# A change to a kernel

A Trainium2 kernel in raw Bass. Each change is traced through the code before it is run; then its result is given, and at the end why.

## The inputs

From the reference program:

~~~python
D_MODEL = 1024
BATCH = 1
SEQ = 1024
DEPTH = 1
D_MIX = D_MODEL
N_BRANCH = 3
LRU_HEADS = 4
LRU_BLOCK = D_MIX // LRU_HEADS
LRU_CONV_WIDTH = 4
LRU_C = 8.0
HGRN_HEADS = 8
HGRN_DK = D_MIX // HGRN_HEADS
HGRN_DV = D_MIX // HGRN_HEADS
HGRN_CHUNK = 64
GATE_CLIP = 30.0
CONF_WIDTH = 31
MEM_LEN = 256
XA_HEADS = 4
XA_HEAD_DIM = D_MODEL // XA_HEADS
D_FF = 4 * D_MODEL
EPS = 1e-6
IN_SPLIT_SIZES = (D_MIX, D_MIX,
                  D_MIX, D_MIX, D_MIX, D_MIX,
                  D_MIX, D_MIX,
                  N_BRANCH * D_MODEL)
N_IN = sum(IN_SPLIT_SIZES)
kernel_name = "hybrid_rglru_hgrn2_conformer_block"
~~~

The reference program's inputs, by name, type and shape:

~~~text
x: float32 [1, 1024, 1024]
mem: float32 [1, 256, 1024]
hgrn_lower_bounds: float32 [1, 1024]
norm_pre_mix: float32 [1, 1024]
norm_post_mix: float32 [1, 1024]
w_in: float32 [1, 1024, 11264]
lru_conv_w: float32 [1, 4, 1024]
lru_conv_b: float32 [1, 1024]
lru_wx: float32 [1, 4, 256, 256]
lru_bx: float32 [1, 1024]
lru_wa: float32 [1, 4, 256, 256]
lru_ba: float32 [1, 1024]
lru_lambda: float32 [1, 1024]
hgrn_norm_g: float32 [1, 128]
conf_dw_w: float32 [1, 31, 1024]
conf_dw_b: float32 [1, 1024]
conf_ln_g: float32 [1, 1024]
conf_ln_b: float32 [1, 1024]
w_branch: float32 [1, 3, 1024, 1024]
w_mix_out: float32 [1, 1024, 1024]
norm_pre_xa: float32 [1, 1024]
norm_post_xa: float32 [1, 1024]
mem_norm_g: float32 [1, 1024]
xa_wq: float32 [1, 1024, 1024]
xa_wkv: float32 [1, 1024, 2048]
xa_wo: float32 [1, 1024, 1024]
norm_pre_mlp: float32 [1, 1024]
norm_post_mlp: float32 [1, 1024]
mlp_w1: float32 [1, 1024, 4096]
mlp_w2: float32 [1, 4096, 1024]
~~~

## The kernel

This version passes the check below. Parts that the changes do not touch are left out, as marked.

~~~python
from contextlib import ExitStack
import concourse.bass as bass
from concourse import mybir
F32 = mybir.dt.float32
F32R = mybir.dt.float32r
U8 = mybir.dt.uint8
ACT = mybir.ActivationFunctionType
ALU = mybir.AluOpType
AX_X = mybir.AxisListType.X
P = 128
D = 1024
T = 1024
M = 256
KB = D // P
HALF = T // 2
QUARTER = HALF // 2
KEPT = KB // 2
CHUNK = 128
NCH = T // CHUNK
LEVELS = 7
TIME_ORDER = (0, 1, 2, 3, 7, 6, 5, 4)
CW, LW = 31, 4
FFB = 4
EPS = 1e-6
# ... lines 25 to 28 left out
XA_SCALE = float(D // XA_HEADS) ** -0.5
MT = M // P
ST = HALF // P
(G_PRE_MIX, G_POST_MIX, G_PRE_XA, G_POST_XA, G_PRE_MLP, G_POST_MLP, G_MEM, HLB, LRU_B, LRU_BX,
# ... lines 33 to 35 left out
NP = CONF_W + CW
# ... lines 37 to 60 left out
class Steps:
    def __init__(self, eng, sem):
        self.eng, self.sem, self.base, self.k = eng, sem, 0, 0
    def at(self, ins):
        ins.then_inc(self.sem, 1)
        self.k += 1
        return self.base + self.k
    def wait(self, value):
        self.eng.wait_ge(self.sem, value)
    def loop(self, per, start=0):
        self.per, self.start, self.before = per, start, self.base + self.k
# ... lines 72 to 82 left out
def build(nc, xT, memT, wall, lru_gates, params, masks, ident_in, out):
    with ExitStack() as ctx:
        def sem(name):
            return ctx.enter_context(nc.semaphore(name))
        def sems(name, n=2):
            return [sem(f"{name}{i}") for i in range(n)]
        origin = -(-nc.sbuf_base // 64) * 64
        def at(name, offset, shape, dt=F32):
            return nc.alloc_sbuf_tensor_at(name, shape, dt, offset=origin + offset)
        ROW = T * 4
        HROW = HALF * 4
        ident = at("ident", 0, [P, P])
        ones = at("ones", 512, [P, P], F32R)
        par = at("par", 1472, [P, KB, NP])
# ... lines 97 to 105 left out
        HT = WGT + 6 * ROW
# ... lines 107 to 109 left out
        CONV = HT + 16 * ROW
# ... lines 111 to 119 left out
        ARENA = CONV + 2 * UB + 7 * ROW
        kv_sb = [at(f"kv{i}", CONV + 2 * i * ROW, s, F32R) for i, s in
                 enumerate(([P, KB, M], [P, KB, M], [P, MT, D], [P, MT, D]))]
# ... lines 123 to 128 left out
        xx = [at(f"xx{h}", CONV + h * 4 * ROW, [P, KB, HALF]) for h in range(2)]
# ... lines 130 to 179 left out
        xs_end = at("xs_end", HT, [P, 4, 2, HALF])
        xs_of = (xs_mix, xs_mix, xs_xa, xs_xa, xs_xa, xs_end)
        nacc = [at(f"nacc{h}", ARENA + 18 * ROW + h * HROW, [P, HALF]) for h in range(2)]
        rn = [at(f"rn{h}", ARENA + 19 * ROW + h * HROW, [P, HALF]) for h in range(2)]
# ... lines 184 to 187 left out
        vh, vl = (at(f"v_{s}", HT + (4 + 2 * i) * ROW, [P, MT, D], F32R) for i, s in enumerate(("hi", "lo")))
# ... lines 189 to 191 left out
        keep_hi, keep_lo = (at(f"keep_{s}", ARENA + i * KEPT * ROW, [P, KEPT, KB, P], F32R) for i, s in enumerate(("hi", "lo")))
        ps = [ctx.enter_context(nc.psum_tensor(f"ps{u}", [P, T], F32)) for u in range(2)]
        xa = ctx.enter_context(nc.psum_tensor("xa", [P, T], F32))
# ... lines 195 to 197 left out
        def key_bank(n):
            return ps[n % 2][:, n // 2 % 2 * HALF:n // 2 % 2 * HALF + M]
        def score_bank(st):
            return (xb[:, 0:M], xb[:, HALF:HALF + M], ps[0][:, 0:M], ps[1][:, 0:M])[st]
        def value_bank(i, dt):
            return ps[dt][:, HALF:] if i < 2 * XA_HEADS - 1 else xb[:, dt * HALF:(dt + 1) * HALF]
        stat = [xa[:, h * HALF:(h + 1) * HALF] for h in range(2)]
        def half_bank(u, r):
            return ps[u][:, r * HALF:(r + 1) * HALF]
# ... lines 207 to 214 left out
        x_d = dram("x_d", [D, T])
# ... lines 216 to 220 left out
        def quarter(q):
            return slice(q * QUARTER, (q + 1) * QUARTER)
        def end_pair(m0, q, t):
            return m0 + t // 2 + (2 * q if t >= KEPT else 0)
        def end_squares(q, t):
            return KB + t + 1 + (KEPT * q if t >= KEPT else 0)
        def end_sums(q, t):
            return KB - 2 + t + (3 * q if t >= KEPT else 0)
        def pc(c, j):
            return par[:, bass.ds(c, 1), j]
# ... lines 231 to 233 left out
        par_in, ident_loaded, mask_in, mem_in = sem("par_in"), sem("ident_loaded"), sem("mask_in"), sems("mem_in")
# ... lines 235 to 237 left out
        k_scaled = sem("k_scaled")
        w_split = sem("w_split")
        w_high = sem("w_high")
        mm_done = sem("mm_done")
        evac = sems("evac")
        dve_step, act_step = sem("dve_step"), sem("act_step")
        exps_ready = sem("exps_ready")
        consts_ready = sem("consts_ready")
        mem_sq_done, mem_acc_done, mem_stat, mem_rt = sem("mem_sq_done"), sem("mem_acc_done"), sem("mem_stat"), sem("mem_rt")
        mem_scaled, mem_normed = sem("mem_scaled"), sem("mem_normed")
        kv_hi_done, keys_stored, kv_stored, cmu_clear = sem("kv_hi_done"), sem("keys_stored"), sem("kv_stored"), sem("cmu_clear")
        xsq_done, xacc_done, x_stat, x_rt = sem("xsq_done"), sem("xacc_done"), sem("x_stat"), sem("x_rt")
        h_normed, h_hi_done, h_split = sem("h_normed"), sem("h_hi_done"), sem("h_split")
        conv_done, conv_stored, glu_stored, glu_loaded = sem("conv_done"), sem("conv_stored"), sem("glu_stored"), sems("glu_loaded")
        lg_loaded, lg_split, xc_ready, xc_hi_done, lru_split = (sem(s) for s in ("lg_loaded", "lg_split", "xc_ready", "xc_hi_done", "lru_split"))
        lmm_done, lgate_done, la_ready, ldec_done, lm_ready, lmult_done, ylru_ready = (
            sem(s) for s in ("lmm_done", "lgate_done", "la_ready", "ldec_done", "lm_ready", "lmult_done", "ylru_ready"))
        ylru_stored = sem("ylru_stored")
        hsig, hsigq, hsigg, diag_done, lv_ready, lv_done, lv_free = (
            sem(s) for s in ("hsig", "hsigq", "hsigg", "diag_done", "lv_ready", "lv_done", "lv_free"))
        vtr_done, vtok_done, kr_ready, ktr_done, krt_done, ds_done, state_ready = (
            sem(s) for s in ("vtr_done", "vtok_done", "kr_ready", "ktr_done", "krt_done", "ds_done", "state_ready"))
        out_done, osq_done, osq_hi_done, osq_split, oc_done, hstat_done, hrt_done, hy_ready, hy_stored, hy_free = (
            sem(s) for s in ("out_done", "osq_done", "osq_hi_done", "osq_split", "oc_done", "hstat_done", "hrt_done", "hy_ready", "hy_stored", "hy_free"))
        gate_stored = sems("gate_stored")
        csum_ready, cmean_mm, cdev_ready, cdev_sq, cvar_ready, cvar_mm, cstd_ready = (
            sem(s) for s in ("csum_ready", "cmean_mm", "cdev_ready", "cdev_sq",
                             "cvar_ready", "cvar_mm", "cstd_ready"))
        cdev_loaded, y_loaded = sems("cdev_loaded", KB // 2), sems("y_loaded")
        y_pre, y_hi_done, y_split = (sem(s) for s in ("y_pre", "y_hi_done", "y_split"))
        g_loaded = sems("g_loaded")
        mg_hi_done, mg_split = (sem(s) for s in ("mg_hi_done", "mg_split"))
        sq_done, sum_used, root_cols = sem("sq_done"), sem("sum_used"), sem("root_cols")
        nacc_ready, nstat_done, nrt_done = sems("nacc_ready"), sems("nstat_done"), sems("nrt_done")
        xs_loaded = sems("xs_loaded", 4)
        x_new, xnsq_done, xn_used, x_stored = (sem(s) for s in ("x_new", "xnsq_done", "xn_used", "x_stored"))
        hn_hi_done, hx_split = sem("hn_hi_done"), sem("hx_split")
        q_hi_done, k_loaded, v_loaded = sem("q_hi_done"), sem("k_loaded"), sem("v_loaded")
        sc_done, nmax_ready, exp_done, total_ready, p_ready, tr_done, pt_hi_done, pt_split, pv_done, o_hi_done, o_split = (
            sem(s) for s in ("sc_done", "nmax_ready", "exp_done", "total_ready", "p_ready", "tr_done", "pt_hi_done", "pt_split",
# ... lines 278 to 283 stand in the diff
        def turned(x, n):
            return x[:, 0:HALF] if n == 0 else x[:, HALF:T][:, ::-1]
        block = ctx.enter_context(nc.Block())
        @block.tensor
        def _(pe):
            def mm3(out, wh, wl, xh, xl, start, stop):
                nc.tensor.matmul(out, wh, xh, start=start, stop=False)
                nc.tensor.matmul(out, wh, xl, start=False, stop=False)
                return nc.tensor.matmul(out, wl, xh, start=False, stop=stop)
            def take(m, u):
                pe.wait_ge(w_split, 2 * (m - M0) + u + 1)
                pe.wait_ge(evac[u], m)
            def product(u, out, hi, lo, cols=slice(None)):
                for k in range(KB):
                    mm = mm3(out, w_hi[:, u, k], w_lo[:, u, k], hi[:, k, cols], lo[:, k, cols], k == 0, k == KB - 1)
                return mm
            def half_of(u, n):
                cols = slice(n * HALF, (n + 1) * HALF)
                return product(u, ps[u][:, cols], h_hi, h_lo, cols)
            def quarter_of(u, n, a):
                cols = slice(n * HALF, (n + 1) * HALF)
                for k in range(a * KB // 2, (a + 1) * KB // 2):
                    mm = mm3(ps[u][:, cols], w_hi[:, u, k], w_lo[:, u, k], h_hi[:, k, cols], h_lo[:, k, cols], k == 0, k == KB - 1)
# ... lines 307 to 332 left out
            def values_tile(n):
                slot, group, pair = KV_SLOT[n % 4], (n - KB) // 4, n % 4
                pe.wait_ge(kvw_loaded[slot], 16 * (n // 4 + 1))
                for mt in range(MT):
                    if n in (KB, KB + 4):
                        pe.wait_ge(evac[mt], KB // 2 - 1 + group)
                    for k in range(2):
                        mm = nc.tensor.matmul(ps[mt][:, group * HALF:(group + 1) * HALF],
# ... lines 341 to 357 left out
            for i in runs(pe, KB):
                m = N_CONF // 2 + i
                if first(i):
                    pe.wait_ge(w_split, 1)
                    pe.wait_ge(evac[0], KB // 2 + 2)
                    for k in range(KB):
                        pe.wait_ge(h_split, k + 1)
                        mm3(ps[0][:, 0:HALF], w_hi[:, 0, k], w_lo[:, 0, k], h_hi[:, k, 0:HALF], h_lo[:, k, 0:HALF], k == 0, k == KB - 1)
# ... lines 366 to 505 left out
            def post_stat(c):
                h, q = c % 2, 2 * (c // 2) + 1
                pe.wait_ge(nacc_ready[h], q)
                if c < 4:
                    nc.tensor.matmul(stat[h], ones[:].bitcast(F32), nacc[h][:], start=True, stop=True).then_inc(nstat_done[h], 1)
                    return
                squares_total(h, slice(0, HALF), KB)
            def squares_total(h, cols, squares):
                nc.tensor.matmul(stat[h][:, cols], ones[:].bitcast(F32), nacc[h][:, cols], start=True, stop=False)
                pe.wait_ge(ysq_done, squares)
                nc.tensor.matmul(stat[h][:, cols], ones[:].bitcast(F32), sqm[:, 1, cols], start=False, stop=True).then_inc(nstat_done[h], 1)
            def quarter_total(q):
                pe.wait_ge(nacc_ready[1], 5 + q)
                squares_total(1, quarter(q), end_squares(q, KB - 1))
            def last_block(n0):
                m0 = n0 // 2
                for j in range(KEPT // 2):
                    half_pair(m0 + j, j, hx_hi[1], hx_lo[1])
                for q in range(2):
                    cols = quarter(q)
                    for t in range(KEPT, KB):
# ... lines 527 to 530 left out
                        for k in range(KB):
                            mm = mm3(half_bank(u, m % 2)[:, 0:QUARTER], keep_hi[:, t - KEPT, k], keep_lo[:, t - KEPT, k],
                                     hx_hi[1][:, k, cols], hx_lo[1][:, k, cols], k == 0, k == KB - 1)
                        mm.then_inc(mm_done, 1)
                        if q and t == KEPT:
                            quarter_total(0)
                quarter_total(1)
            def pre_stat(c):
                h, q = c % 2, 2 * (c // 2) + 2
                pe.wait_ge(nacc_ready[h], q)
                nc.tensor.matmul(stat[h], ones[:].bitcast(F32), nacc[h][:], start=True, stop=True).then_inc(nstat_done[h], 1)
# ... lines 542 to 632 left out
        def _(dve):
            v = nc.vector
            s = Steps(dve, dve_step)
            def done(ins):
                s.wait(s.at(ins))
            def low(out, full, hi):
                return v.tensor_tensor(out, full, hi.bitcast(F32), ALU.subtract)
            def scaled(out, x, gain, r):
                return v.scalar_tensor_tensor(out, x, gain, r, ALU.mult, ALU.mult)
            def newton(y, t, total, scale):
                done(v.scalar_tensor_tensor(t, total, EPS / scale, t, ALU.add, ALU.mult))
                return v.scalar_tensor_tensor(y, t, 1.5, y, ALU.subtract, ALU.mult)
            def add(out, a, b):
                return v.tensor_tensor(out, a, b, ALU.add)
            def mul(out, a, b):
                return v.tensor_tensor(out, a, b, ALU.mult)
            def sub(out, a, b):
                return v.tensor_tensor(out, a, b, ALU.subtract)
            def affine(out, x, a, b):
                return v.tensor_scalar(out, x, a, b, ALU.mult, ALU.add)
# ... lines 653 to 656 left out
            v.memset(eps, EPS)
            def negated(gain):
                return v.tensor_scalar(der[:, NEG + NEG_GAINS.index(gain)], par[:, :, gain], -1.0, None, ALU.mult)
            dve.wait_ge(par_in, 16)
            done(negated(G_MEM))
            for i in range(2):
                dve.wait_ge(mem_in[i], 16)
                rows = slice(4 * i, 4 * i + 4)
                v.tensor_tensor(mem_g[:, rows], mem[:, rows],
                                der[:, NEG + NEG_GAINS.index(G_MEM), rows].rearrange("p (k o) -> p k o", o=1).to_broadcast([P, 4, M]),
                                ALU.mult).then_inc(mem_scaled, 1)
            dve.wait_ge(mem_sq_done, 2)
            v.tensor_reduce(m_acc[:], mem_sq[:].rearrange("p k m -> p m k"), AX_X, ALU.add).then_inc(mem_acc_done, 1)
            dve.wait_ge(mem_rt, 1)
            done(newton(m_r[:], m_acc[:], xa[:, 0:M], 1.0 / D))
            def token_scales():
# ... lines 673 to 675 left out
                v.tensor_reduce(m_rt[:], m_id[:], AX_X, ALU.add).then_inc(mem_normed, 1)
                for gain in NEG_GAINS[1:]:
                    done(negated(gain))
            def derived():
                LB, LB1, CA, TE, TW, TZ, TZ2, TP, TM, TR = (der[:, i] for i in range(10))
                sub(TM, par[:, :, HLB], par[:, :, HLB]).then_inc(consts_ready, 1)
# ... lines 682 to 684 left out
                done(sub(LB, TM, TM))
                affine(LB1, LB, -1.0, 1.0)
                done(v.tensor_scalar(TZ, TW, 2.0, None, ALU.add))
# ... lines 688 to 691 left out
                for c in (13, 11, 9, 7, 5, 3):
                    done(v.scalar_tensor_tensor(TP, TP, 1.0 / c, TZ2, ALU.add, ALU.mult))
                done(v.scalar_tensor_tensor(TP, TP, 1.0, TZ, ALU.add, ALU.mult))
                done(v.tensor_scalar(TM, par[:, :, LRU_LAM], -1.0, 0.0, ALU.mult, ALU.max))
                done(v.scalar_tensor_tensor(TM, TP, 2.0, TM, ALU.mult, ALU.add))
# ... lines 697 to 706 left out
            def square_sums(k):
# ... lines 708 to 710 left out
                else:
                    dve.wait_ge(xacc_done, k)
                    ins = add(x_acc[:], x_acc[:], xsq[:, k % 2])
# ... lines 714 to 722 left out
            def values_low(group, mt):
# ... lines 724 to 726 left out
                v.scalar_tensor_tensor(kv_sb[3][:, mt, cols], ps[mt][:, cols], m_rt[:, mt:mt + 1],
                                       kv_sb[2][:, mt, cols].bitcast(F32), ALU.mult, ALU.subtract).then_inc(evac[mt], 2)
            dve.wait_ge(x_rt, 1)
            done(newton(x_r[:], x_acc[:], xb[:], 1.0 / D))
            for j in range(KB // 2):
                for u in range(2):
                    t = 2 * j + u
                    scaled(ht[:, u], x_sb[:, t], neg_gain(G_PRE_MIX, t), x_r[:]).then_inc(h_normed, 1)
# ... lines 735 to 745 left out
            def conv_taps(src, c, taps, base):
                for j in taps:
                    w = pc(c, CONF_W + j)
                    acc = cacc[j % 2][:]
                    if j == CW - 1:
                        s.wait(base + j - 1)
                        ins = v.scalar_tensor_tensor(cout[:], src[:, j:j + T], w, acc, ALU.mult, ALU.add)
                    elif j >= 2:
                        s.wait(base + j - 1)
                        ins = v.scalar_tensor_tensor(acc, src[:, j:j + T], w, acc, ALU.mult, ALU.add)
# ... lines 756 to 764 left out
            def conv_end(q, stored, last, even=cout, odd=cacc[1]):
                s.wait(last)
                add(cout[:], even[:], odd[:]).then_inc(conv_done, 1)
# ... lines 768 to 770 left out
                add(cmu[:], cmu[:], cout[:]).then_inc(csum_ready, 1)
# ... lines 772 to 774 left out
            def glu(m, p):
                dve.wait_ge(evac[0], m + 1)
                dve.wait_ge(mm_done, 2 * m + 2)
                mul(ub[p][:, PAD:], ps[1][:], sigb[:]).then_inc(evac[1], 1)
            s.loop(CW)
            for i in runs(dve, KB // 2 - 1):
# ... lines 781 to 794 left out
                last = conv_taps(ub[0], 2 * i, range(16, CW), base)
                conv_end(i, not first(i), last)
# ... lines 797 to 807 left out
            for b in range(KB // 2):
                m = N_LRU // 2 + 2 * b
                for p in range(2):
# ... lines 811 to 813 left out
                    for j in range(1, LW):
                        ins = v.scalar_tensor_tensor(lxc[:, p], lxb[p][:, j:j + T], pc(c, LRU_W + j), lxc[:, p], ALU.mult, ALU.add)
# ... lines 816 to 829 left out
                for p in range(2):
                    dve.wait_ge(ldec_done, 2 * b + p + 1)
                    v.scalar_tensor_tensor(ltanh[:, p], lsq[:, p], 1.0, ltanh[:, p], ALU.add, ALU.mult).then_inc(lm_ready, 1)
                for p in range(2):
# ... lines 834 to 836 left out
                    s.wait(s.at(v.tensor_tensor_scan(lga[:, p], ldec[:, p], lgx[:, p], 0.0, ALU.mult, ALU.add)))
# ... lines 838 to 852 left out
            def queries(h, l, last):
                c = 2 ** (l - 1)
                s.wait(last)
# ... lines 856 to 873 left out
            def states(h):
# ... lines 875 to 877 left out
                for c in range(1, NCH - 1):
                    ch = slice(c * CHUNK, (c + 1) * CHUNK)
                    end = TIME_ORDER[c] * CHUNK + (CHUNK - 1 if c < NCH // 2 else 0)
                    ins = v.scalar_tensor_tensor(hg["state"][:, ch], hg["state"][:, (c - 1) * CHUNK:c * CHUNK],
                                                 f[:, end:end + 1], xa[:, ch], ALU.mult, ALU.add)
# ... lines 883 to 892 left out
            def normed_output(h, gated):
                dve.wait_ge(hrt_done, h)
                done(newton(hg["rt"][:], hg["nw"][:], xa[:], 1.0 / P))
                s.wait(gated)
                mul(gg[:], gg[:], hg["rt"][:]).then_inc(hy_ready, 1)
            def head(h):
# ... lines 899 to 902 left out
                for n in range(2):
                    ins = v.tensor_scalar(zc[:, n * HALF:(n + 1) * HALF], turned(ps[0], n), CLIP, -CLIP, ALU.min, ALU.max)
# ... lines 905 to 912 left out
                done(v.scalar_tensor_tensor(f[:], sn[:], lb, sp_[:], ALU.mult, ALU.add))
# ... lines 914 to 916 left out
                last = s.at(v.memset(right(b, 1), 1.0))
# ... lines 918 to 921 left out
                for n in range(2):
                    ins = v.scalar_tensor_tensor(q[:, n * HALF:(n + 1) * HALF], turned(ps[1], n), DK_SCALE, turned(hg["qs"], n),
# ... lines 924 to 926 left out
                queries(h, 1, last)
                last = widen(h, 1)
                dve.wait_ge(ylru_stored, 16 * KB // 2)
                queries(h, 2, last)
# ... lines 931 to 933 left out
                v.tensor_tensor(hg["attn"][:].rearrange("p (n c) -> p n c", c=CHUNK), xb[:].rearrange("p (n c) -> p n c", c=CHUNK),
                                ident[:].rearrange("p (o c) -> p o c", o=1).to_broadcast([P, NCH, CHUNK]), ALU.mult).then_inc(lv_free, 1)
# ... lines 936 to 938 left out
                for l in range(2, LEVELS):
                    last = widen(h, l)
                    if l > 2:
                        dve.wait_ge(lv_done, LEVELS * h + l - 2)
                    queries(h, l + 1, last)
# ... lines 944 to 948 left out
                v.scalar_tensor_tensor(gg[:], ps[1][:], pc(h, HG_G), sp_[:], ALU.mult, ALU.mult).then_inc(evac[1], 1)
# ... lines 950 to 964 left out
            last = conv_taps(ub[1], KB - 2, range(CW), s.base + s.k)
            conv_end(KB // 2 - 1, True, last)
# ... lines 967 to 979 left out
            for i in range(KB // 2):
# ... lines 981 to 983 left out
                if i < KB // 2 - 1:
                    last = conv_taps(ub[i % 2], 2 * i + 1, range(CW), base)
                else:
# ... lines 987 to 990 left out
                    last = conv_taps(ub[i % 2], 2 * i + 1, range(25, CW), base)
                conv_end(i + KB // 2, True, last)
# ... lines 993 to 1000 left out
            def deviations(j):
                dve.wait_ge(cdev_loaded[j], 16)
                for u in range(2):
                    t = 2 * j + u
                    v.scalar_tensor_tensor(cdev[:, t], xa[:], 1.0 / D, cdev[:, t], ALU.mult, ALU.subtract).then_inc(cdev_ready, 1)
            def variance(j):
                for u, buf in enumerate(csq):
# ... lines 1008 to 1011 left out
                    else:
                        dve.wait_ge(cvar_ready, t)
                        ins = add(xb[:] if t < KB - 1 else crs[:], xb[:], buf[:])
                    ins.then_inc(cvar_ready, 1)
            for q in range(24):
# ... lines 1017 to 1025 left out
                for u in range(2):
# ... lines 1027 to 1030 left out
                    else:
                        done(mul(bank, bank, slot[:, u]))
                        dve.wait_ge(evac[u], N_BR // 2 + pair_ahead(q) + 1)
                        add(total, total, bank).then_inc(evac[u], 1)
# ... lines 1035 to 1042 left out
                if q == 10:
                    dve.wait_ge(cstd_ready, 1)
                    done(v.scalar_tensor_tensor(crt[:], xa[:], EPS * D, crt[:], ALU.add, ALU.mult))
                    done(v.scalar_tensor_tensor(xb[:], crt[:], 1.5, crs[:], ALU.subtract, ALU.mult))
            mixed_low(23)
            def post_sums(c, j):
                h = c % 2
                for u in range(2):
# ... lines 1051 to 1056 left out
                    if t < KB - 1:
                        add(sums[h], sums[h], sqm[:, u]).then_inc(sum_used, 1)
                    else:
                        add(nacc[h][:], sums[h], sqm[:, u]).then_inc(nacc_ready[h], 1)
            def root(c, q):
                h = c % 2
                dve.wait_ge(nrt_done[h], q)
                done(newton(rn[h][:], nacc[h][:], stat[h], 1.0 / D))
            def root_in_bank(c, q):
                h = c % 2
                dve.wait_ge(nrt_done[h], q)
                done(v.scalar_tensor_tensor(nacc[h][:], stat[h], EPS * D, nacc[h][:], ALU.add, ALU.mult))
                done(v.scalar_tensor_tensor(stat[h], nacc[h][:], 1.5, rn[h][:], ALU.subtract, ALU.mult))
            def residual(c, j):
                h = c % 2
                pair = xx[h][:, 2 * j:2 * j + 2]
                if c < 4:
# ... lines 1074 to 1076 left out
                    both = stat[h].rearrange("p (o n) -> p o n", o=1).to_broadcast([P, 2, HALF])
                    last = s.at(mul(pair, pair, both))
                else:
                    for u in range(2):
                        t = 2 * j + u
                        last = s.at(scaled(xx[h][:, t], xx[h][:, t], par[:, t, G_POST_MLP:G_POST_MLP + 1], stat[h]))
                s.wait(last)
                dve.wait_ge(xs_loaded[j], 16 * (c + 1))
                sub(pair, xs_of[c][:, j], pair).then_inc(x_new, 1)
            def pre_low(c, j):
                h, gain = c % 2, (G_PRE_XA, G_PRE_MLP)[c // 2]
                hi, lo = ((hx_hi, hx_lo), (yb_hi, yb_lo))[c // 2]
                for u in range(2):
                    t = 2 * j + u
                    dve.wait_ge(hn_hi_done, KB * c + t + 1)
                    ins = v.scalar_tensor_tensor(lo[h][:, t], xx[h][:, t], par[:, t, gain:gain + 1], hi[h][:, t].bitcast(F32),
                                                 ALU.mult, ALU.subtract)
                ins.then_inc(hx_split, 1)
            def pre_sums(c, j):
# ... lines 1096 to 1098 left out
                if j == 0:
                    ins = add(sums[h], sq[:, 0], sq[:, 1])
                else:
                    dve.wait_ge(xn_used, 3 * c + j)
                    done(add(sums[h], sums[h], sq[:, 0]))
                    ins = add(sums[h] if j < 3 else nacc[h][:], sums[h], sq[:, 1])
                ins.then_inc(xn_used if j < 3 else nacc_ready[h], 1)
            def chain(c, pair):
# ... lines 1107 to 1127 left out
                if c < 3:
                    root(c, q + 1)
# ... lines 1130 to 1135 left out
            def token_roots(h):
                cols = slice(4 * h, 4 * h + 4)
                view = nacc[h][:].rearrange("p (s n) -> p s n", n=P)
                done(v.tensor_tensor(view, rn[h][:].rearrange("p (s n) -> p s n", n=P),
                                     ident[:].rearrange("p (o n) -> p o n", o=1).to_broadcast([P, ST, P]), ALU.mult))
                done(v.tensor_reduce(der[:, 15, cols], view, AX_X, ALU.add))
# ... lines 1142 to 1193 left out
            def up_relu(m, h, b, j, r):
                for u in range(2):
# ... lines 1196 to 1199 left out
                    v.scalar_tensor_tensor(sqm[:, u], half_bank(u, r), 0.0, rn[h][:], ALU.max, ALU.mult).then_inc(evac[u], 1)
# ... lines 1201 to 1223 left out
            def down_tile(m, h, j, r, u):
                t = bass.ds(2 * j + u, 1)
                dve.wait_ge(mm_done, 2 * m + u + 1)
                add(xx[h][:, t], xx[h][:, t], half_bank(u, r)).then_inc(evac[u], 1)
# ... lines 1228 to 1230 left out
            def last_sum(h, t):
                if t < 1:
                    return
                dve.wait_ge(ysq_done, KB * h + t + 1)
                if t > 1:
                    dve.wait_ge(ysum_done, (KB - 2) * h + t - 1)
                ins = add(sums[h] if t < KB - 2 else nacc[h][:], sums[h], sqm[:, t % 2])
# ... lines 1238 to 1240 left out
                    dve.sem_inc(nacc_ready[h], 1)
            def end_tile(m0, q, t):
                cols = quarter(q) if t >= KEPT else slice(0, HALF)
                m, u = end_pair(m0, q, t), t % 2
                dve.wait_ge(mm_done, 2 * m + u + 1)
                add(xx[1][:, t, cols], xx[1][:, t, cols], half_bank(u, m % 2)[:, 0:cols.stop - cols.start]).then_inc(evac[u], 1)
            def end_sum(q, t):
                cols = quarter(q) if t >= KEPT else slice(0, HALF)
                dve.wait_ge(ysq_done, end_squares(q, t))
                if t > 1:
                    dve.wait_ge(ysum_done, end_sums(q, t) - 1)
                ins = add(sums[1][:, cols] if t < KB - 2 else nacc[1][:, cols], sums[1][:, cols], sqm[:, t % 2, cols])
                ins.then_inc(ysum_done, 1)
                if t == KB - 2:
                    dve.wait_ge(ysum_done, end_sums(q, t))
                    dve.sem_inc(nacc_ready[1], 1)
# ... lines 1257 to 1271 stand in the diff
                    end_tile(m0, 0, t)
                    if t > 1:
                        end_sum(0, t - 1)
                for t in range(KEPT, KB):
                    end_tile(m0, 1, t)
                    if t > KEPT:
                        end_sum(1, t - 1)
                    if t == KEPT + 1:
                        quarter_root(0)
# ... lines 1281 to 1289 stand in the diff
                for kind, b in MLP_ORDER:
                    if kind == "up" and b == 0:
                        (last_chain if h else chain)(3 + h, lambda j: first_up(m0, h, j))
                        up_low(h, 0, 3)
                    elif kind == "up":
                        wait_sum(m0)
                        with dve.Fori(0, KB // 4) as i:
                            for r in range(2):
                                up_relu(m0 + 2 * i + r, h, b, 2 * i + r, r)
                                up_low(h, b, 2 * i + r)
                        if h == 0 and b == 1:
                            root(3, 4)
                    elif 0 < b < FFB - 1:
                        wait_sum(m0)
                        with dve.Fori(0, KB // 4) as i:
                            for r in range(2):
                                down_out(m0 + 2 * i + r, h, 2 * i + r, r)
# ... lines 1307 to 1315 left out
        def _(act):
            a = nc.scalar
            s = Steps(act, act_step)
            def done(ins):
                s.wait(s.at(ins))
            def copy(out, x, scale=1.0):
                return a.activation(out, x, ACT.Copy, scale=scale)
            def rsqrt(y, t, x, scale):
                done(a.activation(y, x, ACT.Abs_reciprocal_sqrt, bias=eps, scale=scale))
                return a.activation(t, y, ACT.Square, scale=(scale / 2) ** 0.5)
# ... lines 1326 to 1329 left out
            rsqrt(m_r[:], m_acc[:], xa[:, 0:M], 1.0 / D).then_inc(mem_rt, 1)
# ... lines 1331 to 1336 left out
            for n in range(KB):
                act.wait_ge(k_scaled, n + 1)
                copy(kv_sb[0][:, n], k_t[:, n % 2]).then_inc(kv_hi_done, 1)
                square(n)
            def values_high(group):
                act.wait_ge(mem_normed, 1)
                act.wait_ge(mm_done, KB + 4 * (group + 1))
                for mt in range(MT):
                    cols = slice(group * HALF, (group + 1) * HALF)
                    a.activation(kv_sb[2][:, mt, cols], ps[mt][:, cols], ACT.Identity, scale=m_rt[:, mt:mt + 1]).then_inc(kv_hi_done, 1)
            act.wait_ge(x_stat, 1)
            rsqrt(x_r[:], x_acc[:], xb[:], 1.0 / D).then_inc(x_rt, 1)
            for t in range(KB):
                act.wait_ge(h_normed, t + 1)
                copy(h_hi[:, t], ht[:, t % 2]).then_inc(h_hi_done, 1)
# ... lines 1352 to 1355 left out
            done(a.activation(der[:, 4], par[:, :, LRU_LAM], ACT.Abs))
            a.activation(der[:, 3], der[:, 8], ACT.Exp)
            a.activation(der[:, 4], der[:, 4], ACT.Exp, scale=-1.0).then_inc(exps_ready, 1)
            act.wait_ge(keys_stored, 32)
            with act.Fori(0, KB) as c:
# ... lines 1361 to 1363 left out
                a.activation(sigb[:], ps[0][:], ACT.Sigmoid).then_inc(evac[0], 1)
            def gelu(m, p):
                act.wait_ge(mm_done, 2 * m + p + 3)
                a.activation(lgel[:, p], ps[p][:], ACT.Gelu_apprx_tanh).then_inc(evac[p], 1)
            s.loop(2)
            for b in runs(act, KB // 2):
                s.body(b)
                m = N_LRU // 2 + 2 * b
                for p in range(2):
                    act.wait_ge(mm_done, 2 * m + p + 1)
                    copy(lxb[p][:, LW - 1:], ps[p][:]).then_inc(evac[p], 1)
                if not first(b):
                    act.wait_ge(ylru_ready, 2 * b)
                for p in range(2):
                    act.wait_ge(xc_ready, 2 * b + p + 1)
                    copy(lxc_hi[:, p], lxc[:, p]).then_inc(xc_hi_done, 1)
# ... lines 1380 to 1386 left out
                for p in range(2):
                    act.wait_ge(la_ready, 2 * b + p + 1)
                    a.activation(ltanh[:, p], lga[:, p], ACT.Tanh, scale=-1.0)
# ... lines 1390 to 1396 left out
            def state_keys(h):
                act.wait_ge(ktr_done, h)
                last = (NCH - 1) * CHUNK
                copy(hg["krt"][:, 0:last], xa[:, 0:last]).then_inc(krt_done, 1)
            def output(h):
# ... lines 1402 to 1407 left out
                copy(osq_hi, hg["osq"][:]).then_inc(osq_hi_done, 1)
                for n in range(2):
                    ins = copy(hg["oc"][:, n * HALF:(n + 1) * HALF], turned(xb, n))
# ... lines 1411 to 1414 left out
            def head(h):
# ... lines 1416 to 1419 left out
                for out_, sign in ((hg["sp"], 1.0), (hg["sn"], -1.0)):
                    a.activation(out_[:], hg["zc"][:], ACT.Sigmoid, scale=sign).then_inc(hsig, 1)
# ... lines 1422 to 1424 left out
                a.activation(hg["qs"][:], ps[1][:], ACT.Sigmoid).then_inc(hsigq, 1)
# ... lines 1426 to 1428 left out
                for n in range(2):
                    ins = copy(hg["vt"][:, n * HALF:(n + 1) * HALF], turned(ps[0], n))
# ... lines 1431 to 1433 left out
                a.activation(hg["sp"][:], ps[1][:], ACT.Sigmoid).then_inc(hsigg, 1)
                act.wait_ge(vtr_done, h + 1)
                copy(hg["vtok"][:], xa[:]).then_inc(vtok_done, 1)
# ... lines 1437 to 1444 left out
            def branch_high(p):
                idx, j = divmod(p, 4)
                y = yst[p % 2]
                if BR_ORDER[idx][0] == 2:
                    for u in range(2):
                        act.wait_ge(y_pre, KB * BR_ORDER[idx][1] + 2 * j + u + 1)
                        c = 2 * j + u
                        last = s.at(a.activation(y[:, u], y[:, u], ACT.Silu, bias=pc(c, CONF_LB), scale=pc(c, CONF_G)))
                    s.wait(last)
                else:
                    act.wait_ge(y_loaded[p % 2], 16 * (p // 2 + 1))
                copy(yb_hi[idx % 2][:, 2 * j:2 * j + 2], y[:]).then_inc(y_hi_done, 1)
            for i in range(4):
                for r in range(3):
                    for u, buf in enumerate((sigb, gbuf)):
# ... lines 1460 to 1463 left out
                        a.activation(buf[:], ps[u][:], ACT.Sigmoid).then_inc(evac[u], 1)
# ... lines 1465 to 1468 left out
            def mixed_high(q):
                h, j = BR_ORDER[q // 4][1], q % 4
                for u in range(2):
                    t = 2 * j + u
                    act.wait_ge(evac[u], N_BR // 2 + q + 1)
                    copy(hx_hi[h][:, t], macc[h][:, t]).then_inc(mg_hi_done, 1)
            for q in range(24):
# ... lines 1476 to 1489 left out
                if q == 10:
                    act.wait_ge(cvar_mm, 1)
                    rsqrt(crs[:], crt[:], xa[:], 1.0 / D).then_inc(cstd_ready, 1)
            mixed_high(23)
            def post_evict(c, j):
# ... lines 1495 to 1502 left out
                for u in range(2):
# ... lines 1504 to 1510 left out
                    a.activation(xx[h][:, t], half_bank(u, j % 2), ACT.Identity, scale=par[:, t, gain:gain + 1]).then_inc(evac[u], 1)
            def norm_root(c, q):
                h = c % 2
                act.wait_ge(nstat_done[h], q)
                rsqrt(rn[h][:], nacc[h][:], stat[h], 1.0 / D).then_inc(nrt_done[h], 1)
            def load_residual(c, j):
                act.dma_start(xs_of[c][:, j], rows_pair(xT if c < 2 else x_d, j, c % 2)).then_inc(xs_loaded[j], 16)
            def new_x(c, j):
                h = c % 2
                act.wait_ge(x_new, 4 * c + j + 1)
                pair = xx[h][:, 2 * j:2 * j + 2]
# ... lines 1522 to 1528 left out
                for u in range(2):
                    t = 2 * j + u
                    a.activation(hi[:, t], xx[h][:, t], ACT.Identity, scale=par[:, t, gain:gain + 1]).then_inc(hn_hi_done, 1)
# ... lines 1532 to 1562 left out
            def query_high(h, t):
                act.wait_ge(mm_done, N_Q + KB * h + t + 1)
                copy(yb_hi[h][:, t], half_bank(t % 2, t // 2 % 2)).then_inc(q_hi_done, 1)
# ... lines 1566 to 1577 left out
            def exponentials(i):
                if i >= 2:
                    act.wait_ge(tr_done, MT * (i - 1))
                for st in range(ST):
# ... lines 1582 to 1586 left out
                    a.activation(prob[i % 2][:, st], score_bank(st), ACT.Exp, bias=small[:, 4 + c % 4:5 + c % 4], scale=der[:, 15, col:col + 1],
# ... lines 1588 to 1595 left out
            for i in range(2 * XA_HEADS):
                h, hd = divmod(i, XA_HEADS)
                for mt in range(MT):
# ... lines 1599 to 1601 left out
                    copy(pt_hi[:, mt], xa[:, mt * HALF:(mt + 1) * HALF]).then_inc(pt_hi_done, 1)
                if i + 2 < 2 * XA_HEADS:
                    exponentials(i + 2)
                for dt in range(2):
                    act.wait_ge(pv_done, 2 * i + dt + 1)
                    copy(yb_hi[h][:, 2 * hd + dt], value_bank(i, dt)).then_inc(o_hi_done, 1)
            act.wait_ge(o_split, 4 * XA_HEADS)
            for j in range(4):
                post_evict(2, j)
            chain(2, lambda j: post_evict(3, j))
            def up_square(m, h, b, j):
                for u in range(2):
                    act.wait_ge(evac[u], m + 1)
                    a.activation(sqm[:, u], sqm[:, u], ACT.Square).then_inc(ffsq_done, 1)
                for u in range(2):
                    n = KB * (FFB * h + b) + 2 * j + u
                    act.wait_ge(ffsq_done, n + 1)
                    copy(hx_hi[b % 2][:, bass.ds(2 * j + u, 1)], sqm[:, u]).then_inc(ff_hi_done, 1)
            def end_square(m0, q, t):
                cols = quarter(q) if t >= KEPT else slice(0, HALF)
                act.wait_ge(evac[t % 2], end_pair(m0, q, t) + 1)
# ... lines 1623 to 1628 stand in the diff
                rsqrt(rn[1][:, cols], nacc[1][:, cols], stat[1][:, cols], 1.0 / D).then_inc(nrt_done[1], 1)
            for h in range(2):
                m0 = (N_MLP + h * 2 * FFB * KB) // 2
                for kind, b in MLP_ORDER:
                    if kind == "up" and b == 0:
                        if h:
                            act.wait_ge(mm_done, 2 * m0)
                            for j in range(4):
                                load_residual(4, j)
                        (last_chain if h else chain)(3 + h, lambda j: up_square(m0 + j, h, b, j))
                    elif kind == "up":
                        with act.Fori(0, KB // 2) as j:
                            up_square(m0 + j, h, b, j)
                        if h == 0 and b == 1:
                            norm_root(3, 4)
                    elif b == 0:
                        act.wait_ge(x_stored, 16 * 16)
                        with act.Fori(0, KB // 4) as i:
                            for r in range(2):
                                j = 2 * i + r
                                for u in range(2):
                                    act.wait_ge(mm_done, 2 * (m0 + j) + u + 1)
                                    copy(xx[h][:, bass.ds(2 * j + u, 1)], half_bank(u, r)).then_inc(evac[u], 1)
                    elif b == FFB - 1 and h:
                        act.wait_ge(mm_done, 2 * m0)
                        for j in range(4):
# ... lines 1655 to 1665 stand in the diff
                            if t > 2:
                                act.wait_ge(ysum_done, (KB - 2) * h + t - 2)
                            a.activation(sqm[:, t % 2] if t else sums[h], xx[h][:, t], ACT.Square).then_inc(ysq_done, 1)
                    m0 += KB // 2
        @block.gpsimd
        def _(pool):
            nc.gpsimd.memset(small[:, 12:13], 0.0).then_inc(w_high, 1)
            pool.wait_ge(w_high, 1)
            def split(i, u, prior):
                pool.wait_ge(w_loaded[u], 16 * i + 16)
                pool.wait_ge(mm_done, prior)
                nc.gpsimd.tensor_tensor(small[:, 13:14], small[:, 12:13], small[:, 12:13], ALU.add)
                nc.gpsimd.tensor_scalar(w_hi[:, u], w_raw[:, u], 1.0, 1.0, ALU.mult, ALU.mult).then_inc(w_high, 1)
                pool.wait_ge(w_high, 2 * i + u + 2)
                nc.gpsimd.tensor_tensor(w_lo[:, u], w_raw[:, u], w_hi[:, u].bitcast(F32), ALU.subtract).then_inc(w_split, 1)
            def weighted(i):
                for pair in range(2):
                    pool.wait_ge(total_ready, 2 * i + pair + 1)
                    p = prob[i % 2][:, 2 * pair:2 * pair + 2]
                    total = small[:, 8 + 2 * pair:10 + 2 * pair].rearrange("p (s o) -> p s o", o=1).to_broadcast([P, 2, M])
                    nc.gpsimd.tensor_tensor(p, p, total, ALU.mult).then_inc(p_ready, 1)
            wo = (N_WO - N_CONF) // 2
            for i in runs(pool, wo):
                for u in range(2):
                    split(i, u, 2 * (M0 + i) + u - 1 if not first(i) else 2 * (M0 + i) + 2 * u - 2)
            split(wo, 0, N_WO - 1)
            for i in range(XA_HEADS):
                weighted(i)
            split(wo, 1, N_WO)
            for i in range(XA_HEADS, 2 * XA_HEADS):
                weighted(i)
            with pool.Fori(wo + 1, (N_END - KEPT - N_CONF) // 2) as i:
                for u in range(2):
                    split(i, u, 2 * (M0 + i) + u - 1)
            pool.wait_ge(mm_done, N_MLP + 6 * KB)
            for t in range(KEPT):
                n = N_END - KEPT + t - N_CONF
                pool.wait_ge(w_loaded[t % 2], 16 * (n // 2) + 16)
# ... lines 1704 to 1709 stand in the diff
                if type(m) is not int or m > M0:
                    sp.wait_ge(w_split, 2 * (m - M0) + u - 1)
                sp.dma_start(w_raw[:, u], wall[bass.ds(2 * m + u - shift, 1)].rearrange("o p n -> p (o n)")).then_inc(w_loaded[u], 16)
            def weight_tiles(n0, n1, shift=0):
                with sp.Fori(n0 // 2, n1 // 2) as m:
                    for u in range(2):
                        weights(m, u, shift)
            def weights_of(m, q):
                weights(m + q // 2, q % 2)
            def kv_weights(n):
                slot = KV_SLOT[n % 4]
                if n >= 4:
                    sp.wait_ge(mm_done, n - 3)
                sp.dma_start(w_kv[:, slot], wall[n:n + 1].rearrange("o p n -> p (o n)")).then_inc(kvw_loaded[slot], 16)
            def mem_half(i):
                sp.dma_start(mem[:, 4 * i:4 * i + 4], memT[i * HALF:(i + 1) * HALF].rearrange("(k p) m -> p k m", p=P)).then_inc(mem_in[i], 16)
            sp.dma_start(par[:], params).then_inc(par_in, 16)
# ... lines 1727 to 1862 left out
            for n in (N_MIX, N_MIX + KB, N_Q):
                shift += KB if n == N_MIX + KB else 0
                weight_tiles(n, n + KB, shift)
            shift += KB
            kv_in = ((kh, k_loaded), (kl, k_loaded), (vh, v_loaded), (vl, v_loaded))
            for t in range(KB):
                weights((N_Q + KB) // 2 + t // 2, t % 2, shift)
                if t == KB // 2:
                    sp.wait_ge(mm_done, N_Q + KB)
                if t >= KB // 2:
                    q = t - KB // 2
                    buf, loaded = kv_in[q]
                    sp.dma_start(buf[:].bitcast(F32).rearrange("p a b -> p (a b)"), kv_d[q]).then_inc(loaded, 16)
            weight_tiles(N_WO, N_WO + KB, shift)
            weight_tiles(N_WO + KB, N_MLP, shift + KB)
            shift += KB
# ... lines 1879 to 1886 stand in the diff
def kernel(x, mem, hgrn_lower_bounds, norm_pre_mix, norm_post_mix, w_in, lru_conv_w, lru_conv_b, lru_wx, lru_bx,
           lru_wa, lru_ba, lru_lambda, hgrn_norm_g, conf_dw_w, conf_dw_b, conf_ln_g, conf_ln_b, w_branch, w_mix_out,
           norm_pre_xa, norm_post_xa, mem_norm_g, xa_wq, xa_wkv, xa_wo, norm_pre_mlp, norm_post_mlp, mlp_w1, mlp_w2):
    import numpy as np
    import concourse.bacc as bacc
    from concourse.bass_utils import run_bass_kernel_spmd
    f32 = np.float32
    def tiles(w):
        w = np.asarray(w, f32)
        return w.reshape(KB, P, -1, P).transpose(2, 1, 0, 3).reshape(-1, P, KB * P)
    win = tiles(np.asarray(w_in)[0]).reshape(-1, KB, P, KB * P)
    lx, ly, hq, hf, hi, hgate, ca, cg = (win[i] for i in range(8))
    wk, wv = np.asarray(xa_wkv)[0][:, :D], np.asarray(xa_wkv)[0][:, D:]
    wv = np.asarray(wv, f32).reshape(KB // 2, 2, P, 2, HALF).transpose(3, 0, 2, 1, 4).reshape(KB, P, KB * P)
    wall = [tiles(wk), wv]
    for c in range(KB):
# ... lines 1903 to 1911 left out
    for kind, b in MLP_ORDER:
        block = slice(b * D, (b + 1) * D)
# ... lines 1914 to 1918 left out
    for j, v in ((G_PRE_MIX, norm_pre_mix), (G_POST_MIX, norm_post_mix), (G_PRE_XA, norm_pre_xa),
                 (G_POST_XA, norm_post_xa), (G_PRE_MLP, norm_pre_mlp), (G_POST_MLP, norm_post_mlp),
# ... lines 1921 to 1937 left out
    out = nc.dram_tensor("out", [D, T], F32, kind="ExternalOutput").ap()
# ... lines 1939 to 1941 left out
~~~

## The check

Each version is built for the chip and then run in the instruction-level simulator with its race detector on. The run must end, and the outputs must be finite and agree with the reference within bounds. A version can fail by a data race, a semaphore race, a deadlock, NaN or inf, wrong values, a read of memory that it has not written, or a refusal by the build. The simulator fills memory that was never written with NaN and refuses most reads of bytes that still belong to an earlier tile.

## Change 1, to the kernel above

~~~diff
--- before.py
+++ after.py
@@ -278,6 +278,8 @@
                              "pv_done", "o_hi_done", "o_split"))
         ffsq_done, ff_hi_done, ff_split, ysq_done, ysum_done = (sem(s) for s in ("ffsq_done", "ff_hi_done", "ff_split", "ysq_done", "ysum_done"))
         out_stored = sem("out_stored")
+        end_root, end_root_copied, end_gain, end_scaled, end_x = (
+            sem(x) for x in ("end_root", "end_root_copied", "end_gain", "end_scaled", "end_x"))
         def pairs(x, at0, step, n, skip, c, one=1):
             x = x[:]
             return bass.AP(x.tensor, x.offset + at0, [x.ap[0], [step, 2], [skip, n], [one, c]])
@@ -1257,15 +1259,19 @@
             def quarter_root(q):
                 cols = quarter(q)
                 dve.wait_ge(nrt_done[1], 5 + q)
-                done(newton(rn[1][:, cols], nacc[1][:, cols], stat[1][:, cols], 1.0 / D))
+                done(v.scalar_tensor_tensor(nacc[1][:, cols], stat[1][:, cols], EPS * D, nacc[1][:, cols], ALU.add, ALU.mult))
+                v.scalar_tensor_tensor(stat[1][:, cols], nacc[1][:, cols], 1.5, rn[1][:, cols], ALU.subtract, ALU.mult).then_inc(end_root, 1)
+                dve.wait_ge(end_root, q + 1)
             def quarter_residual(q, j):
                 cols = quarter(q)
-                for t in (2 * j, 2 * j + 1):
-                    last = s.at(scaled(xx[1][:, t, cols], xx[1][:, t, cols], par[:, t, G_POST_MLP:G_POST_MLP + 1], rn[1][:, cols]))
+                pair = xx[1][:, 2 * j:2 * j + 2, cols]
+                to = ps[j % 2][:, j // 2 * HALF:(j // 2 + 1) * HALF].rearrange("p (t n) -> p t n", t=2) if q else pair
+                for u in range(2):
+                    t = 2 * j + u
+                    last = s.at(scaled(to[:, u], xx[1][:, t, cols], par[:, t, G_POST_MLP:G_POST_MLP + 1], stat[1][:, cols]))
                 s.wait(last)
                 dve.wait_ge(xs_loaded[j], 16 * 6)
-                pair = xx[1][:, 2 * j:2 * j + 2, cols]
-                sub(pair, xs_end[:, j, :, cols], pair).then_inc(x_new, 1)
+                sub(pair, xs_end[:, j, :, cols], to).then_inc(x_new, 1)
             def last_block(m0):
                 wait_sum(m0)
                 for t in range(KB):
@@ -1281,9 +1287,8 @@
                     if KEPT < t < KB - 1:
                         quarter_residual(0, t - KEPT - 1)
                 quarter_residual(0, 2)
-                quarter_residual(0, 3)
                 quarter_root(1)
-                for j in range(4):
+                for j in range(3):
                     quarter_residual(1, j)
             for h in range(2):
                 m0 = (N_MLP + h * 2 * FFB * KB) // 2
@@ -1623,6 +1628,14 @@
                 if t > 2 and (q == 0 or t > KEPT + 1):
                     act.wait_ge(ysum_done, end_sums(q, t - 2))
                 a.activation(sqm[:, t % 2, cols] if t else sums[1], xx[1][:, t, cols], ACT.Square).then_inc(ysq_done, 1)
+            def last_pair_gain(q):
+                act.wait_ge(ysq_done, end_squares(q, KB - 1))
+                for t in (KB - 2, KB - 1):
+                    x = xx[1][:, t, quarter(q)]
+                    a.activation(x, x, ACT.Identity, scale=par[:, t, G_POST_MLP:G_POST_MLP + 1]).then_inc(end_gain, 1)
+            def root_copy(q):
+                act.wait_ge(end_root, q + 1)
+                copy(rn[1][:, quarter(q)], stat[1][:, quarter(q)]).then_inc(end_root_copied, 1)
             def quarter_norm(q):
                 cols = quarter(q)
                 act.wait_ge(nstat_done[1], 5 + q)
@@ -1655,11 +1668,16 @@
                             load_residual(5, j)
                         for t in range(KB):
                             end_square(m0, 0, t)
+                        last_pair_gain(0)
                         for t in range(KEPT, KB):
                             end_square(m0, 1, t)
                             if t == KEPT:
                                 quarter_norm(0)
+                            if t == KEPT + 1:
+                                root_copy(0)
+                        last_pair_gain(1)
                         quarter_norm(1)
+                        root_copy(1)
                     elif b == FFB - 1:
                         for t in range(KB):
                             act.wait_ge(evac[t % 2], m0 + t // 2 + 1)
@@ -1704,6 +1722,15 @@
                 nc.gpsimd.tensor_scalar(keep_hi[:, t], w_raw[:, t % 2], 1.0, 1.0, ALU.mult, ALU.mult).then_inc(w_high, 1)
                 pool.wait_ge(w_high, n + 2)
                 nc.gpsimd.tensor_tensor(keep_lo[:, t], w_raw[:, t % 2], keep_hi[:, t].bitcast(F32), ALU.subtract).then_inc(w_split, 1)
+            pool.wait_ge(xs_loaded[3], 16 * 6)
+            for q in range(2):
+                pair = xx[1][:, KB - 2:KB, quarter(q)]
+                root = rn[1][:, quarter(q)].rearrange("p (o n) -> p o n", o=1).to_broadcast([P, 2, QUARTER])
+                pool.wait_ge(end_gain, 2 * q + 2)
+                pool.wait_ge(end_root_copied, q + 1)
+                nc.gpsimd.tensor_tensor(pair, pair, root, ALU.mult).then_inc(end_scaled, 1)
+                pool.wait_ge(end_scaled, q + 1)
+                nc.gpsimd.tensor_tensor(pair, xs_end[:, 3, :, quarter(q)], pair, ALU.subtract).then_inc(end_x, 1)
         @block.sync
         def _(sp):
             def weights(m, u, shift=0):
@@ -1879,8 +1906,11 @@
             weight_tiles(N_MLP, N_MLP + 2 * FFB * KB, shift)
             weight_tiles(N_MLP + 2 * FFB * KB, N_END, shift + 2 * FFB * KB)
             for q in range(2):
-                for j in range(4):
-                    sp.wait_ge(x_new, 4 * (5 + q) + j + 1)
+                for j in (0, 1, 3, 2):
+                    if j == 3:
+                        sp.wait_ge(end_x, q + 1)
+                    else:
+                        sp.wait_ge(x_new, 20 + 3 * q + j + 1)
                     rows = out[2 * j * P:(2 * j + 2) * P, HALF + q * QUARTER:HALF + (q + 1) * QUARTER]
                     sp.dma_start(rows.rearrange("(t p) n -> p t n", p=P), xx[1][:, 2 * j:2 * j + 2, quarter(q)]).then_inc(out_stored, 16)
             sp.wait_ge(out_stored, 16 * 12)
~~~

### Trace

1. The diff, hunk by hunk.
 - Five new semaphores: `end_root`, `end_root_copied`, `end_gain`, `end_scaled`, `end_x`.
 - `quarter_root` writes the root into PSUM `stat[1][:, cols]` instead of SBUF `rn[1]`. `quarter_residual` reads it there. For q=1 it puts the product into `ps[j % 2]`.
 - DVE drops pair j=3 of both quarters.
 - ACT gains `last_pair_gain` (in-place scale of `xx[1]` tiles 6 and 7) and `root_copy` (`stat[1]` to `rn[1]`), with their calls.
 - Pool multiplies by the root and subtracts from `xs_end` for pair 3.
 - SP stores in order 0, 1, 3, 2 and waits on `end_x` for 3.

2. Semaphore counts. `x_new` gets 4 per block for c=0..4, so 20 before the last block. Quarter 0 now gives 21..23 and quarter 1 gives 24..26. SP waits `20 + 3 * q + j + 1`: 21, 22, 23 for q=0 and 24, 25, 26 for q=1. `end_x` is 1 and 2, waited as `q + 1`. `end_gain` rises by 2 per quarter, waited as 2 and 4. `end_root`, `end_root_copied` and `end_scaled` each have one producer and reach 2. Eight stores are still issued, so `out_stored` at 16 * 12 keeps its meaning. Counts close.

3. Is there a cycle of waits? ACT runs `end_square(1,4)`, `quarter_norm(0)`, `end_square(1,5)`, `root_copy(0)`. `root_copy(0)` needs `end_root` 1. DVE at t=5 runs `end_tile(1,5)`, `end_sum(1,4)`, `quarter_root(0)`. These need the square of tile 4 and `nrt_done[1]` = 5 + 0, both issued by ACT before `root_copy(0)`. `end_square(1,5)` needs only `end_tile(1,5)`, which DVE runs before the root. At the end, `quarter_norm(1)` precedes `root_copy(1)`, and DVE's `quarter_root(1)` needs only the former. Pool sits last in its program and blocks no one but SP. `last_pair_gain(0)` waits `end_squares(0,7)` = 8+7+1 = 16, and (1) waits 20; both are met by ACT's preceding squares. No cycle.

4. Pair 3 data. `end_square` of tiles 6 and 7 reads the columns first; the gain waits on those squares. DVE's `end_tile` for these columns precedes the squares through `evac`. Pool waits `end_gain` 2q+2, `end_root_copied` q+1 and `xs_loaded[3]` 96. `rn[1][:, cols]` is written by `root_copy` only after `end_root`, which follows DVE's last read of `rn[1]`. All Pool operands are SBUF, which Pool needs. Its second operation waits on `end_scaled`. The sign matches: the root is (t - 1.5) * y, and the subtraction from `xs_end` is the same as before. Closed.

5. Operand rules. `scaled(to[:, u], xx, par, stat)` has one PSUM tensor input, and `sub(pair, xs_end, to)` has one. The PSUM writes are fp32. `to` is one 512-column bank seen as two rows of 256: j=0 gives `ps[0]` low, j=1 `ps[1]` low, j=2 `ps[0]` high. By `quarter_root(1)`, DVE has consumed every tile through `mm_done` and PE's only later work was the total in `xa`. Waits stand between the products and the subtraction (`s.wait(last)`). The scratch banks close.

6. Who else touches the bank of `stat[1]`? `stat[1]` is `xa[:, HALF:]`, 512 fp32 columns, one 2 KiB bank. `quarter(0)` is columns 0..255 and `quarter(1)` is columns 256..511 of that same bank, on all 128 partitions. Formerly DVE read quarter 0 only inside `quarter_root(0)`; the residuals read `rn[1]` in SBUF. Now each residual of quarter 0 reads the bank.

7. DVE order in the second quarter, by hand: t=4: `end_tile(1,4)`. t=5: `end_tile`, `end_sum(1,4)`, `quarter_root(0)`, `quarter_residual(0,0)`. t=6: `end_tile`, `end_sum(1,5)`, `quarter_residual(0,1)`. t=7: `end_tile(1,7)`, `end_sum(1,6)`; `KEPT < t < KB - 1` is false. Then `quarter_residual(0, 2)`, then `quarter_root(1)`.
 `end_sum(1,6)` has t == KB - 2, so it waits for its own sum and executes `dve.sem_inc(nacc_ready[1], 1)`.

8. PE at that moment. `quarter_total(1)` does `pe.wait_ge(nacc_ready[1], 5 + q)`, i.e. 6, then `squares_total` issues `nc.tensor.matmul(stat[h][:, cols], ones..., start=True, stop=False)` into columns 256..511. `quarter_total(0)` took 5, so the increment in step 7 is the sixth. PE finished its last product before `end_tile(1,7)` could pass `mm_done`, so it already has little or nothing but this wait in front of it.
 The second matmul waits `ysq_done` 20, the square of tile 7, which depends only on `end_tile(1,7)`.

9. Is there any order between these matmuls and `quarter_residual(0,2)`? DVE raises `nacc_ready[1]` before it issues `scaled(to[:, 0], ..., stat[1][:, 0:256])` and the same for tile 5. PE waits on no later DVE event, and DVE waits for no PE event until `nrt_done[1]` inside `quarter_root(1)`. So PE writes columns 256..511 while DVE reads columns 0..255 of one bank in the same quadrants. The Trainium skill's PSUM page says a TensorE write and a VectorE access to one bank and quadrant at once raise a collision even at disjoint columns, and that the guard must be by bank and quadrant, not by address. This is an unordered bank conflict. The timing makes overlap likely, since the same increment releases PE and leads DVE into its read.

10. The remaining place: `root_copy(0)` on ACT and `quarter_residual(0,0)` on DVE are both released by `end_root` = 1 and read the same columns of that bank. `root_copy(1)` and `quarter_residual(1,0)` do the same after `end_root` = 2. The bytes are only read, so no byte race arises, but the same page counts a ScalarE read against a VectorE read as a collision. These too are unordered, and `root_copy(0)` comes earlier in time. `root_copy(0)` against PE's second total closes: `nacc_ready` 6 needs the square of tile 6, which ACT issues after the copy on its strict FIFO queue.

11. Does `start=True` on quarter 1 destroy the root in quarter 0? The PSUM page says only the bits of the zero region are cleared, not the data, and quarter 0 gets no later accumulating matmul. Values stay right where the collision is ignored.

12. Weighing. Counts, deadlock, operand legality, pair 3 and the arithmetic close. What stands is the bank of `stat[1]`, now read by DVE through quarter 0's residuals while PE's second total (step 9) and ACT's copy (step 10) may touch it. The first met would be the ACT/DVE reads if reads against reads are reported, else PE's write during `quarter_residual(0,2)`; both are the same class. The remaining doubt is whether the check reports a conflict when the columns are disjoint. The forecast is a PSUM bank conflict.

Verdict before the run: it fails with a data race (chance of passing: 27 in 100).

### Result

The version failed with a data race.

~~~text
PsumBankConflict: PSUM bank conflict (core 0): Activation READ(xa) and the earlier DVE READ(xa) both use PSUM bank 5, partitions 0-31, and nothing orders them: the earlier instruction is DVE instruction #1619 and engine Activation is only synchronized with DVE instructions through #1617.
Prior Instruction I-10413 : DVE TensorScalarPtr out=[dt.float32@xx1_82_set+512:[[4096, 128], [1, 256]]] in=[dt.float32@xx1_82_set+512:[[4096, 128], [1, 256]], dt.float32@par_51_set+56:[[408, 128], [1, 1]], dt.float32@xa_set+512:[[1024, 128], [1, 256]]] op0=AluOpType.mult reverse0=False op1=AluOpType.mult reverse1=False apply_transpose=False is_tensor_scalar_addr=False is_scalar_tensor_tensor=True is_tensor_tensor_scan=False negate_second_output=False  update:S[dve_step]++1
Current Instruction I-11969 : ACT Activation wait:S[end_root]>=1 out=[dt.float32@rn1_157_set:[[512, 128], [1, 256]]] in=[dt.float32@xa_set+512:[[1024, 128], [1, 256]], 0, 1, 0] func=ActivationFunctionType.Copy  update:S[end_root_copied]++1
~~~

## Trying a fix

Step 10 found it: DVE #1619 is the `scaled` read of `stat[1]` in `quarter_residual(0, 0)`, I-11969 is `root_copy(0)`, and bank 5 is that half of `xa`. DVE must wait for `end_root_copied`; step 9's PE write must wait for `x_new` 23.

~~~diff
--- before.py
+++ after.py
@@ -519,4 +519,6 @@
             def quarter_total(q):
                 pe.wait_ge(nacc_ready[1], 5 + q)
+                if q:
+                    pe.wait_ge(x_new, 23)
                 squares_total(1, quarter(q), end_squares(q, KB - 1))
             def last_block(n0):
@@ -1263,4 +1265,5 @@
                 v.scalar_tensor_tensor(stat[1][:, cols], nacc[1][:, cols], 1.5, rn[1][:, cols], ALU.subtract, ALU.mult).then_inc(end_root, 1)
                 dve.wait_ge(end_root, q + 1)
+                dve.wait_ge(end_root_copied, q + 1)
             def quarter_residual(q, j):
                 cols = quarter(q)
~~~

Each copy now ends before DVE reads the root again, and the second total follows the last read of quarter 0. `x_new` is 20 + 3 = 23 before `quarter_root(1)` waits on PE, so no cycle arises there. `root_copy(0)` stands behind `end_square(1, 5)`, whose tile DVE added before the root. The remaining risk is a fault in Pool's pair or the scratch banks that the conflict hid; a pass is likely. Chance of passing: 88 in 100.

The patched version passed the check.

The pass shows the reported conflict gone with both waits in place; the patched version was not run on a chip. The patch cures the fault and keeps the root in PSUM. It gives up the overlap of `root_copy` with DVE's residuals, and of the second total with `quarter_residual(0, 2)`. Count 23 also waits for a subtraction outside the bank. No run left out the `x_new` wait alone, so no run shows that the check asks for it; the ground for it is step 9's unordered pair.

## Why change 1 failed

The rule that decides, on the Trainium skill's PSUM page: two engines' accesses to one bank and quadrant must be ordered, reads against reads included. A semaphore on the write of the root orders each reader after that write, not one reader against the other. Before the change the residuals read the root from `rn[1]` in SBUF. On a chip, overlapping reads raise `PSUM_COLLISION`, with mostly wrong data.

The trace in hindsight. Step 10 decided it, and step 12 ranked that pair first if reads against reads are reported; the run settles that they are. Step 9's conflict holds from the printed lines, but no run showed it: the failing run stopped earlier, and the patched version orders that pair. Whether the check reports disjoint columns therefore stays open, since the reported reads use the same columns. The `root_copy(1)` pair of step 10 was likewise never reported, and the patched version orders it too.

Step 8 is wrong that the square of tile 7 depends only on `end_tile(1,7)`: `end_square(1, 7)` also waits for the sum of `end_sum(1, 5)`. DVE issues that sum before `end_tile(1,7)`, so step 9 is not affected. Step 10 is wrong to call its place the remaining one: `quarter_norm(1)` on ACT reads columns 256 to 511 of the same bank after PE's second total, and before the patch nothing ordered that read against `quarter_residual(0, 2)`. The wait for `x_new` 23 orders it as well.

To carry over. When a value is moved into PSUM, check that every later access to it is ordered against each access by another engine to that bank and quadrant, read or write and at any columns; a semaphore on the write orders neither of two readers against the other.
